# A change to a kernel

A Trainium2 kernel in raw Bass. Each change is traced through the code before it is run; then its result is given, and at the end why.

## The inputs

From the reference program:

~~~python
D_MODEL = 1024
BATCH = 1
SEQ = 256
DEPTH = 2
GRID_W = 64
CTX_LEN = 256
N_MIXERS = 2
N_HEADS = 16
HEAD_DIM = D_MODEL // N_HEADS
NA_KH = 8
NA_KW = 16
NA_QCB = NA_KW
NA_KCB = 2 * NA_KW
WA_KV_HEADS = 4
WA_GROUPS = N_HEADS // WA_KV_HEADS
WA_WINDOW = 128
WA_BLOCK = 128
D_FF = 2816
FFN_RES = 0.5
ROPE_BASE = 10000.0
N_MOD = 9
ALPHA = (2 * DEPTH) ** 0.25
BETA = (8 * DEPTH) ** -0.25
LN_EPS = 1e-5
NEG_INF = -1e30
N_NA_LAYERS = (DEPTH + 1) // 2
N_WA_LAYERS = DEPTH // 2
EPS = 1e-6
FFN_DIM = 1408
Q_BLOCK = 128
SB_HEADS = 4
SB_HEAD_DIM = 64
SB_WIDTH = SB_HEADS * SB_HEAD_DIM
ML_HEADS = 4
ML_HEAD_DIM = 128
ML_WIDTH = ML_HEADS * ML_HEAD_DIM
ML_CHUNK = 128
ML_CONV = 4
ML_FORGET_BIAS_LO = 3.0
ML_FORGET_BIAS_HI = 6.0
MLA_HEADS = 4
MLA_NOPE = 64
MLA_ROPE = 32
MLA_QK = MLA_NOPE + MLA_ROPE
MLA_V = 64
MLA_WIDTH = MLA_HEADS * MLA_V
MLA_Q_RANK = 256
MLA_KV_RANK = 128
ROPE_THETA = 10000.0
N_BRANCH = 3
N_IN = sum(w for _, w in SEGMENTS)
_drawn_inputs = setup_inputs
def setup_inputs(seed=0):
    out = dict(first_inputs(seed))
    for name, value in second_inputs(seed + 1).items():
        if name != "x":
            out[name + "_2"] = value
    return out
def setup_inputs(seed=0):
    import zlib
    import numpy as np
    out = dict(_drawn_inputs(seed))
    spreads = {}
    factors = {'b_mod': 4.81,
     'na_rpb': 8.0,
     'wa_sinks': 8.0,
     'ffn1_norm_2': 4.368,
     'mix_norm_2': 3.165,
     'ml_conv_b_2': 50.69,
     'ml_out_norm_2': 7.252,
     'mla_q_norm_2': 8.0,
     'mla_kv_norm_2': 8.0,
     'mla_q_gain_2': 8.0,
     'mla_k_gain_2': 8.0,
     'ffn2_norm_2': 5.486}
    for name, (base, spread) in spreads.items():
        noise = np.random.default_rng([zlib.crc32(name.encode()), seed]).standard_normal(out[name].shape)
        drawn = base * np.exp(spread * noise) if base else spread * noise
        out[name] = __import__('jax').numpy.asarray(drawn.astype(out[name].dtype))
    for name, factor in factors.items():
        out[name] = (out[name] * factor).astype(out[name].dtype)
    return out
~~~

## The kernel

This version passes the check below. Parts that the changes do not touch are left out, as marked.

~~~python
from contextlib import ExitStack
import numpy as np
import concourse.bass as bass
from concourse import mybir
P = 128
D = 1024
KC = D // P
S = 256
T2 = 2 * S
FF = 2816
HALF = FF // 2
FC = HALF // P
# ... lines 13 to 35 left out
class Tally:
# ... lines 37 to 45 left out
    def at(self, *label):
        label = label[0] if len(label) == 1 else label
        if (self.name, label) not in self.book:
            self.book.setdefault("missing", set()).add((self.name, label))
        return self.sem, self.book.get((self.name, label), 1)
def columns(*widths):
    at, out = 0, {}
# ... lines 53 to 73 left out
        at, n = cols[name]
# ... lines 75 to 152 left out
    for ph in phases.values():
        ph.u0 = u
        u += ph.n
    return phases
def build(nc, A, book):
# ... lines 158 to 169 left out
    banks = ctx.enter_context(nc.psum_tensor("banks", [P, 8, 512], F32))
# ... lines 171 to 262 left out
        at, n = cols[name]
        return table[:, at:at + n]
    def vec2(l, name, k=0, n=1):
        at = VEC2[name][0] + k
# ... lines 267 to 290 left out
    PE_, ACT_, DVE_, POOL_ = tally("pe_step"), tally("act_step"), tally("dve_step"), tally("pool_step")
# ... lines 292 to 311 left out
    def split_lo(dve, u, it=None, early=False):
        if u >= n_units or (it is None and u in split_early and not early):
            return
        n = unit_size[u]
        dve.wait_ge(hi_done, plus(u + 1, 2, it))
        dve.tensor_tensor(wlo[u % 2][:, 0:n], raw[u % 2][:, 0:n], whi[u % 2][:, 0:n].bitcast(F32),
                          ALU.subtract).then_inc(lo_done, 1)
# ... lines 319 to 331 left out
    def split_lo_piece(dve, u, piece):
# ... lines 333 to 340 left out
        else:
            ins.then_inc(*DVE_.up(("first half lo", u)))
    def split_lo_half(dve, u, piece):
# ... lines 344 to 348 left out
        else:
            ins.then_inc(*DVE_.up(("first half lo", u)))
    def sweep(e, ph, one, tail=0):
# ... lines 352 to 418 left out
    def first_latents_pe(pe, u, s):
        pe.wait_ge(*DVE_.at("first half lo", u))
# ... lines 421 to 432 left out
        u0, u1 = ph.u0, ph.u0 + 1
# ... lines 434 to 507 left out
    def start_loads(sp):
        def chunk(n):
# ... lines 510 to 520 left out
        chunk(0)
        load(sp, phases["L0.ffn0.in0"], 0, 0, None)
        residual(0)
        chunk(1)
        chunk(2)
        residual(1)
        chunk(3)
        load(sp, phases["L0.ffn0.in0"], 1, 1, None)
        chunk(4)
        residual(2)
        chunk(5)
        residual(3)
        chunk(6)
        chunk(7)
# ... lines 535 to 547 left out
    def start_units_pe(pe):
        def chunk(u, k):
# ... lines 550 to 561 left out
        for k in range(KC + SECOND_BEHIND):
            if k + SCALES_AHEAD < KC:
                scale_column_pe(pe, k + SCALES_AHEAD)
            if k < KC:
                pe.wait_ge(*DVE_.at("u", 0, k))
                chunk(0, k)
            if k == SECOND_BEHIND:
                start_unit(pe, 1)
            if k >= SECOND_BEHIND:
                chunk(1, k - SECOND_BEHIND)
    def start_vectors_dve(dve, n):
        at = VEC1["b_mod"][0] + n
# ... lines 574 to 578 left out
    def start_dve(dve):
# ... lines 580 to 584 left out
        for n in range(KC):
# ... lines 586 to 590 left out
            if n == 0:
                split_lo(dve, 0)
# ... lines 593 to 595 left out
            if n == 4:
                split_lo(dve, 1, early=True)
# ... lines 598 to 609 left out
        at = VEC1["b_mod"][0]
# ... lines 611 to 819 left out
    def norm_in_parts_dve(dve, s, gated_by, ready):
        u0 = out_of(s).u0
        split_lo(dve, u0 + 3)
# ... lines 823 to 868 left out
        split_lo(dve, u0 + 5, early=True)
# ... lines 870 to 884 left out
    def last_context_dve(dve, i, next_unit):
# ... lines 886 to 905 left out
        if i == 2:
# ... lines 907 to 910 left out
            split_lo(dve, next_unit)
# ... lines 912 to 932 left out
        u0 = out_of(s).u0
# ... lines 934 to 970 left out
        before = None if cc <= 4 else part
# ... lines 972 to 1061 left out
        u0 = phases[f"M{l}.z"].u0
# ... lines 1063 to 1092 left out
        at = VEC2[name][0]
# ... lines 1094 to 1127 left out
    def norm2_dve(dve, s, l, name, x_hi, x_lo):
        u = TAKES[s].u0 + 2
        dve.wait_ge(*ACT_.at("rstd", s))
        for cc in range(KC + 1):
            if cc == 3:
                first_z_dve(dve, l, 0)
                split_lo(dve, u)
# ... lines 1135 to 1160 left out
    seen, at = {}, 0
    for name, ph in phases.items():
# ... lines 1163 to 1165 left out
    WIDE = dict(hi=fhi, lo=flo, a=silu_a, full=hidden)
    NARROW = dict(hi=f2hi, lo=f2lo, a=silu_a2, full=hidden2)
    folded_seen, at = {}, 0
# ... lines 1169 to 1172 left out
        ph = phases[name]
# ... lines 1174 to 1184 left out
    def folded_in_dve(dve, name, s, buf):
        ph = phases[name]
        def one(u, i, it):
            f, g = seen[name] + u - ph.u0, folded_seen[name] + u - ph.u0
            if u == ph.u0:
                if s == 7:
                    split_lo(dve, u + 2)
# ... lines 1192 to 1198 left out
            if u == ph.u0 and s != 7:
                split_lo(dve, u + 2)
# ... lines 1201 to 1204 left out
            if it is not None or ph.u0 < u < ph.u0 + ph.n - 1:
                split_lo(dve, u + 2, it)
            dve.wait_ge(f_hi, plus(f + 1, 2, it))
            dve.tensor_tensor(buf["lo"][:, i, 0:S], buf["full"][:, u % 2, 0:S],
# ... lines 1209 to 1211 left out
        ph = phases[name]
# ... lines 1213 to 1227 left out
        ph = phases[name]
# ... lines 1229 to 1241 left out
    def ffn_in_dve(dve, name, T, buf):
        ph = phases[name]
        def one(u, i, it):
            f = seen[name] + u - ph.u0
            if (T == T2 or u == ph.u0) and (u > ph.u0 or name != "L0.ffn0.in1"):
                split_lo(dve, u + 1, it)
# ... lines 1248 to 1253 left out
            if T == S and (it is not None or u + 1 < ph.u0 + ph.n):
                split_lo(dve, u + 2, it)
            dve.wait_ge(f_hi, plus(f + 1, 2, it))
            dve.tensor_tensor(buf["lo"][:, i, 0:T], buf["full"][:, u % 2, 0:T],
# ... lines 1258 to 1263 left out
    def ffn_out_pe(pe, name, T, buf, s=None):
        ph, before = phases[name], seen[name.replace("out", "in")]
        for i in range(ph.n if s is None else 2):
            start_unit(pe, ph.u0 + i)
            for half in range(2):
                feature_major(pe, ph.u0 + i, half, range(FC), buf["hi"], buf["lo"], T,
                              arrived=(lambda k: (f_split, before + k + 1)) if i + half == 0 else None)\
                    .then_inc(product, 1)
        if s is not None:
            out_in_parts_pe(pe, ph, FC, buf["hi"], buf["lo"], s)
    def out_pe(pe, name, T, x_hi, x_lo, arrived, s=None):
        ph = phases[name]
# ... lines 1276 to 1289 left out
        ph = phases[name]
# ... lines 1291 to 1321 left out
            squares_act(act, s, T, last_evicted(ph), (KC - 1,))
    def out_dve(dve, name, T, gated_by, ready, s=None):
        ph = phases[name]
        for i in range(2 if s in (1, 2, 3, 4) else ph.n):
            u = ph.u0 + i
            if i or name not in ("M0.wo", "M1.wo"):
                split_lo(dve, u + 1)
            if (s in FOLDED or s in FIRST_FOLDED) and i:
                for cc in (2 * i - 2, 2 * i - 1):
                    folded_lo_dve(dve, s, cc) if s in FOLDED else first_lo_dve(dve, s, cc)
            for half in range(2):
                cc = 2 * i + half
                dve.wait_ge(product, 2 * u + half + 1)
                if ready is not None:
                    dve.wait_ge(*ready(cc))
                for kind, a, b in kinds(T):
                    ins = dve.scalar_tensor_tensor(h[:, cc, a:b], banks[:, bank(u, half), a:b], gated_by(cc, kind),
                                                   h[:, cc, a:b], ALU.mult, ALU.add)
                if half == 0 and i == ph.n - 1:
                    ins.then_inc(*DVE_.up(("half of last unit", ph.u0)))
            ins.then_inc(evicted, 1)
            if name in MOD_FIRST:
                for n in range(MODS_PER_UNIT[name]):
                    if name == "L0.ffn0.out0" and i == ph.n - 1 and n == 1:
                        split_lo(dve, u + 2)
                    mod_products(dve, MOD_FIRST[name] + MODS_PER_UNIT[name] * i + n)
            if name == "M0.ffn0.out0" and i == 0:
                rope_angles_dve(dve)
                rope_reduce_dve(dve, 0)
            if name == "M0.ffn0.out0" and i == 1:
                rope_reduce_dve(dve, 1)
        if s in (1, 2, 3, 4):
            norm_in_parts_dve(dve, s, gated_by, ready)
        if s in FOLDED or s in FIRST_FOLDED:
            for cc in (KC - 2, KC - 1):
                folded_lo_dve(dve, s, cc) if s in FOLDED else first_lo_dve(dve, s, cc)
            if s in FIRST_FOLDED:
                split_lo_piece(dve, TAKES[s].u0 + 1, 0)
                split_lo_piece(dve, TAKES[s].u0 + 1, 1)
            else:
                split_lo(dve, TAKES[s].u0 + 1, early=True)
    def gate1(s):
        return lambda cc, kind: vG[:, s, cc, kind:kind + 1]
    def block1_ffn(engine, e, tag, s, T):
        after = dict(s=s + 1, T=T)
        if engine == "pe":
            for half in range(2):
                ffn_in_pe(e, f"{tag}.in{half}", s, T, uhi, ulo)
                ffn_out_pe(e, f"{tag}.out{half}", T, WIDE, s + 1 if half and T == T2 else None)
            if T == S:
                means_pe(e, s + 1, T, last_evicted(phases[f"{tag}.out1"]))
        if engine == "act":
            for half in range(2):
                ffn_in_act(e, f"{tag}.in{half}", T, WIDE)
                if half and T == T2:
                    norm_in_parts_act(e, s + 1)
                else:
                    out_act(e, f"{tag}.out{half}", **(after if half else {}))
        if engine == "dve":
            for half in range(2):
                ffn_in_dve(e, f"{tag}.in{half}", T, WIDE)
                out_dve(e, f"{tag}.out{half}", T, gate1(s),
                        last_evicted(phases[f"{tag}.out0"]) if half else lambda cc: POOL_.at("h", s, cc),
                        s + 1 if half and T == T2 else None)
        if engine == "pool":
            for part in ("in0", "out0", "in1"):
                if f"{tag}.{part}" in MOD_FIRST:
                    mod_loads(e, f"{tag}.{part}")
            if T == T2:
                if s == 3:
                    window_load(e)
                norm_in_parts_pool(e, s + 1)
            else:
                sums_pool(e, s + 1, T, last_evicted(phases[f"{tag}.out1"]), True)
    def window_load(pool):
        pool.wait_ge(mod_done, 2 * (MOD_CHUNKS - KC))
        pool.dma_start(window_tables, A["const_wa"]).then_inc(window_loaded, 16)
    def score_bank(n, side):
        return 4 * ((n + 1) % 2) + side
    def scores_pe(pe, tag, steps, n):
# ... lines 1402 to 1407 stand in the diff
                    mm = pe.matmul(banks[:, score_bank(n, side), 0:steps[n]["n"]], t[q], t[k],
                                   start=(i == 0), stop=(i == 2))
                    if i == 2:
                        mm.then_inc(*PE_.up((tag, "scores", n)))
            return
        for side, t in enumerate(steps[n]["tiles"]):
            pe.matmul(banks[:, score_bank(n, side), 0:steps[n]["n"]], t["q"], t["k"], start=True, stop=True)\
                .then_inc(*PE_.up((tag, "scores", n)))
    def attention_pe(pe, tag, steps):
        def transposes(n):
            w = steps[n]["n"]
            if n >= 1:
                pe.wait_ge(*ACT_.at(tag, "probs_t", n - 1))
            for side in range(2):
                pe.wait_ge(*DVE_.at(tag, "probs", n, side))
                for j in range(w // P):
                    mm = pe.transpose(banks[:, 2 + side, j * P:(j + 1) * P], probs(n, side)[:, j * P:(j + 1) * P],
                                      ident)
                mm.then_inc(*PE_.up((tag, "transposed", n, side)))
        def values(n):
            t = steps[n]
            pe.wait_ge(*ACT_.at(tag, "probs_t", n))
            if t["first"] and t["group"] >= 2:
                pe.wait_ge(*DVE_.at(tag, "out", t["group"] - 2))
            last = t["n"] // P - 1
            for j in range(last + 1):
                for side, tile in enumerate(t["tiles"]):
                    p0, a = tile["at"]
                    mm = pe.matmul(banks[p0:p0 + HD, 6 + t["group"] % 2, a:a + P], tile["v"][j],
                                   probs_t(n, side, t["most"])[:, j * P:(j + 1) * P],
                                   start=(j == 0), stop=(j == last))
            mm.then_inc(*PE_.up((tag, "values", n)))
        N = len(steps)
        for n in range(N + 1):
            if n + 2 < N:
                scores_pe(pe, tag, steps, n + 2)
            if n < N:
                transposes(n)
            if n >= 1:
                values(n - 1)
    def exps_act(act, tag, steps, n):
        w = steps[n]["n"]
        for side, t in enumerate(steps[n]["tiles"]):
            i = 2 * (n % 2) + side
            act.wait_ge(*DVE_.at(tag, "max", n, 1 if t["added"] is None else side))
            if n >= 2:
                act.wait_ge(*PE_.at(tag, "transposed", n - 2, side))
            act.activation(probs(n, side)[:, 0:w], banks[:, score_bank(n, side), 0:w], ACT.Exp, scale=-1.0,
                           bias=small[:, i:i + 1], accum_out=small[:, 4 + i:5 + i])\
                .then_inc(*ACT_.up((tag, "exp", n)))
            if t["sink"] is not None:
                act.activation(small[:, 8 + i:9 + i], t["sink"], ACT.Exp, bias=small[:, i:i + 1])\
                    .then_inc(*ACT_.up((tag, "sink", n, side)))
    def attention_act(act, tag, steps, y_hi, begun):
        N = len(steps)
        for n in range(N + 2):
            if begun <= n < N:
                exps_act(act, tag, steps, n)
            if 1 <= n <= N:
                m = n - 1
                w = steps[m]["n"]
                if m >= 2:
                    act.wait_ge(*PE_.at(tag, "values", m - 2))
                for side in range(2):
                    act.wait_ge(*PE_.at(tag, "transposed", m, side))
                    act.copy(probs_t(m, side, steps[m]["most"])[:, 0:w], banks[:, 2 + side, 0:w])\
                        .then_inc(*ACT_.up((tag, "probs_t", m)))
            if n >= 2 and steps[n - 2]["last"]:
                t = steps[n - 2]
                act.wait_ge(*PE_.at(tag, "values", n - 2))
                w = t["width"]
                act.copy(y_hi[:, t["chunk"], 0:w], banks[:, 6 + t["group"] % 2, 0:w])\
                    .then_inc(*ACT_.up((tag, "out", t["group"])))
    def attention_max_dve(dve, tag, steps, n):
        i, b, w = 2 * (n % 2), score_bank(n, 0), steps[n]["n"]
        lowest, of_rest = small[:, i:i + 2], small[:, 120 + i:122 + i]
        tiles = steps[n]["tiles"]
        if tiles[0]["added"] is None:
            dve.tensor_reduce(lowest, banks[:, b:b + 2, 0:w], AX.X, ALU.min).then_inc(*DVE_.up((tag, "max", n, 1)))
            return
        if tag == "L0":
            dve.tensor_reduce(of_rest, banks[:, b:b + 2, S:w], AX.X, ALU.min).then_inc(*DVE_.up())
            dve.wait_ge(*DVE_.here())
        for side, t in enumerate(tiles):
            if t["added ready"] is not None:
                dve.wait_ge(*t["added ready"])
            if tag == "L0":
                part, floor = banks[:, b + side, 0:S], of_rest[:, side:side + 1]
            else:
                part, floor = banks[:, b + side, :].rearrange("p (a b) -> p a b", a=2), t["sink below"]
            dve.tensor_tensor_reduce(part, part, t["added"], 1.0, floor, ALU.add, ALU.min,
                                     lowest[:, side:side + 1]).then_inc(*DVE_.up((tag, "max", n, side)))
    def attention_dve(dve, tag, steps, y_hi, y_lo):
        N = len(steps)
        for n in range(N + 3):
# ... lines 1503 to 1508 stand in the diff
                total, inv = small[:, 4 + i:6 + i], small[:, 12 + i:14 + i]
                dve.wait_ge(*ACT_.at(tag, "exp", m))
                if steps[m]["tiles"][1]["sink"] is not None:
                    dve.wait_ge(*ACT_.at(tag, "sink", m, 1))
                    dve.tensor_tensor(total, total, small[:, 8 + i:10 + i], ALU.add).then_inc(*DVE_.up())
                    dve.wait_ge(*DVE_.here())
                dve.reciprocal(inv, total).then_inc(*DVE_.up())
                dve.wait_ge(*DVE_.here())
                for side, t in enumerate(steps[m]["tiles"]):
                    pr = probs(m, side)[:, 0:t["n"]]
                    dve.tensor_scalar(pr, pr, inv[:, side:side + 1], None, ALU.mult)\
                        .then_inc(*DVE_.up((tag, "probs", m, side)))
            if n >= 3 and steps[n - 3]["last"]:
                t = steps[n - 3]
                dve.wait_ge(*ACT_.at(tag, "out", t["group"]))
                w = t["width"]
                dve.tensor_tensor(y_lo[:, t["chunk"], 0:w], banks[:, 6 + t["group"] % 2, 0:w],
                                  y_hi[:, t["chunk"], 0:w].bitcast(F32), ALU.subtract)\
                    .then_inc(*DVE_.up((tag, "out", t["group"])))
    def step(tiles, **more):
        n = tiles[0]["n"]
        return dict(tiles=tiles, n=n, **more)
    def na_steps():
        steps = []
        for ck in range(KC):
            for t in range(4):
                k0 = 0 if t < 2 else S
                tiles = []
                for side in range(2):
                    hd, p0 = 2 * ck + side, HD * side
                    tiles.append(dict(
                        q=qT[p0:p0 + HD, ck, t * P:(t + 1) * P], k=kT[p0:p0 + HD, ck, k0:T2], n=T2 - k0,
                        added=na_bias[ck % 2][:, side, t * S:(t + 1) * S] if t < 2 else None, sink=None,
                        v=[vv[:, kt, hd * HD:(hd + 1) * HD] for kt in range(k0 // P, 4)], at=(p0, t * P)))
                    tiles[-1]["added ready"] = POOL_.at("bias", hd, t) if t < 2 else None
                steps.append(step(tiles, group=ck, chunk=ck, first=(t == 0), last=(t == 3), width=T2, most=T2))
        return steps
    def wa_steps():
        steps = []
        for ck in range(KC):
            for t in range(2):
                tiles = []
                for side in range(2):
                    hd = 8 * (ck // 4) + ck % 4 + 4 * side
                    kv, p0 = 2 * (ck // 4) + side, HD * side
                    rows, qs, ks = slice(p0, p0 + HD), slice(t * P, t * P + P), ck // 4
                    tiles.append(dict(
                        **{"q hi": split_hi_of(ck)[rows, qs], "q lo": split_lo_of(ck)[rows, qs],
                           "k hi": split_hi_of(KC + ks)[rows, :], "k lo": split_lo_of(KC + ks)[rows, :]}, n=T2,
                        added=(window_mask[:, P:5 * P].rearrange("p (a b) -> p a b", a=2) if t == 0 else
                               window_mask[:, 0:6 * P].rearrange("p (a b) -> p a b", a=2)[:, :, 0:S]),
                        sink=sinks[:, hd:hd + 1], **{"sink below": sinks_below[:, hd:hd + 1]},
                        v=[vv[:, kt, kv * HD:(kv + 1) * HD] for kt in range(4)], at=(p0, t * P)))
                    tiles[-1]["added ready"] = (mask_loaded, 16)
                steps.append(step(tiles, group=ck, chunk=ck, first=(t == 0), last=(t == 1), width=S, most=T2))
        return steps
    def qkv_pe(pe, tag, s, Tq):
        for what, T in (("q", Tq), ("k", T2)):
            ph = phases[f"{tag}.{what}"]
            first = 0
            if what == "q" and Tq == T2:
                first_two_units_pe(pe, ph, s)
                first = 2
            elif what == "q":
                first_latents_pe(pe, ph.u0, s)
                first = 1
            elif Tq == S:
                for k in range(KC):
                    pe.wait_ge(*DVE_.at("u", s, k, 1))
            for i in range(first, ph.n):
                start_unit(pe, ph.u0 + i)
                for half in range(2):
                    feature_major(pe, ph.u0 + i, half, range(KC), uhi, ulo, T).then_inc(product, 1)
                if tag == "L1" and what == "q" and i < 3:
                    wa_rope_pe(pe, (2 * i - 2, 2 * i - 1))
                if tag == "L1" and what == "k":
                    wa_rope_pe(pe, range(4, KC))
        ph = phases[f"{tag}.v"]
        for i in range(ph.n):
            u = ph.u0 + i
            start_unit(pe, u)
            for tile in range(4):
                if i == ph.n - 1:
                    before_v_tile_pe(pe, tag, tile)
                out = banks[:, bank(u, tile // 2), (tile % 2) * 256:(tile % 2) * 256 + 256]
                mm = token_major(pe, u, out, tile, 0, 256, uhi, ulo)
                if tile % 2:
                    mm.then_inc(product, 1)
        before_v_tile_pe(pe, tag, 4)
    def before_v_tile_pe(pe, tag, tile):
        if tag == "L0":
            if tile == 0:
                scores_pe(pe, tag, na_steps(), 0)
            if tile == 2:
                pe.wait_ge(evicted, phases["L0.v"].u0 + 3)
                scores_pe(pe, tag, na_steps(), 1)
            return
# ... lines 1606 to 1612 stand in the diff
            scores_pe(pe, tag, wa_steps(), 1)
    def qkv_act(act, tag, Tq):
        for what, T, dst, scale in (("q", Tq, qT, -HD ** -0.5), ("k", T2, kT, 1.0)):
            ph = phases[f"{tag}.{what}"]
            ahead = tag == "L1" and what == "q"
            for i in range(ph.n):
                u = ph.u0 + i
                if i == 0 or not ahead:
                    split_hi(act, u + 1)
                if ahead and i < ph.n - 1:
                    split_hi(act, u + 2)
                if ahead and i == 2:
                    context_norm_act(act, 4, range(4, KC))
                for half in range(2):
                    act.wait_ge(product, 2 * u + half + 1)
                    ins = act.activation(dst[:, 2 * i + half, 0:T], banks[:, bank(u, half), 0:T], ACT.Copy, scale=scale)
                ins.then_inc(evicted, 1)
                if tag == "L1" and what == "k":
                    rotated_hi_act(act, range(4))
                if ahead and i < 2:
                    context_norm_act(act, 4, range(2 * i, 2 * i + 2))
        ph = phases[f"{tag}.v"]
        for i in range(ph.n):
# ... lines 1636 to 1642 stand in the diff
                if tag == "L1" and half:
                    act.wait_ge(mod_done, 2 * (MOD_CHUNKS - KC))
                    exps_act(act, tag, wa_steps(), 0)
                act.wait_ge(product, 2 * u + half + 1)
# ... lines 1647 to 1653 stand in the diff
        for what in "qkv":
# ... lines 1655 to 1661 stand in the diff
                if name == "L0.q" and i >= 2:
                    for n in range(2):
                        mod_products(dve, MOD_FIRST[name] + 2 * (i - 2) + n)
                if name in MODS_PER_UNIT:
                    for n in range(MODS_PER_UNIT[name]):
                        mod_products(dve, MOD_FIRST[name] + MODS_PER_UNIT[name] * i + n)
                if name == "L1.q":
# ... lines 1669 to 1674 stand in the diff
        ph = phases[f"{tag}.v"]
        e.wait_ge(evicted, ph.u0 + ph.n)
    def split_hi_of(j):
        return q_parts[:, j, S:T2] if j < KC else k_parts[:, j - KC + 2, 0:T2]
    def split_lo_of(j):
        return q_parts[:, j, 0:S] if j < KC else k_parts[:, j - KC, 0:T2]
    def rotated_full(j):
        return qT[:, j, 0:S] if j < KC else kT[:, j - KC, 0:T2]
    def rotated_hi_act(act, chunks):
        for j in chunks:
            act.wait_ge(*DVE_.at("rotated", j))
            act.copy(split_hi_of(j), rotated_full(j)).then_inc(*ACT_.up(("rotated hi", j)))
    def rotated_lo_dve(dve, chunks):
        for j in chunks:
            dve.wait_ge(*ACT_.at("rotated hi", j))
            dve.tensor_tensor(split_lo_of(j), rotated_full(j), split_hi_of(j).bitcast(F32), ALU.subtract)\
                .then_inc(*DVE_.up(("rotated lo", j)))
    def rope_chunk(j):
        return qT[:, j, 0:S] if j < KC else kT[:, j - KC, 0:S]
    def wa_rope_pe(pe, chunks):
        for j in chunks:
            pe.wait_ge(evicted, phases["L1.q"].u0 + j // 2 + 1)
            if j >= 4:
                pe.wait_ge(*DVE_.at("rotated", j - 4))
            if j == 2:
                pe.wait_ge(*DVE_.at("centred", 4, KC - 1, 1))
            pe.matmul(banks[:, 4 + j % 4, 0:S], c("rope_perm"), rope_chunk(j), start=True, stop=True)\
                .then_inc(*PE_.up(("swapped", j)))
    def wa_rope_dve(dve, units_done):
        chunks = {3: range(4), 4: range(4, KC), 5: (8, 9)}.get(units_done, ())
        for j in chunks:
            x = rope_chunk(j)
            t = sums[:, j % 2, 0:S]
            dve.wait_ge(window_loaded, 16)
            dve.wait_ge(*PE_.at("swapped", j))
            dve.tensor_tensor(t, banks[:, 4 + j % 4, 0:S], c("rope_sin"), ALU.mult).then_inc(*DVE_.up())
# ... lines 1711 to 1717 stand in the diff
            for side in range(2):
                pool.dma_start(na_bias[ck % 2][:, side, :], A["na_rpb"][2 * ck + side])\
                    .then_inc(bias_loaded[ck % 2][side], 16)
        load_pair(0)
        load_pair(1)
        mask = c("na_mask").rearrange("p (o c) -> p o c", o=1).to_broadcast([P, S // GRID_W, GRID_W])
        for ck in range(KC):
            for t in range(2):
                for side in range(2):
                    if t == 0:
                        pool.wait_ge(bias_loaded[ck % 2][side], 16 * (ck // 2 + 1))
                    if ck >= 2:
                        pool.wait_ge(*DVE_.at("L0", "probs", 4 * ck - 5 + 2 * t + side, 1))
                    bias = na_bias[ck % 2][:, side, t * S:(t + 1) * S].rearrange("p (r c) -> p r c", c=GRID_W)
                    pool.tensor_tensor(bias, mask, bias, ALU.subtract).then_inc(*POOL_.up(("bias", 2 * ck + side, t)))
            if 1 <= ck < KC - 1:
                pool.wait_ge(*DVE_.at("L0", "max", 4 * (ck - 1) + 1, 1))
                load_pair(ck + 1)
    Z_KV, Z_CONV, Z_CQ, Z_OSIG, Z_MLV = 3, 4, 8, 9, 11
    def z_evicted(e, l, i):
        e.wait_ge(evicted, phases[f"M{l}.z"].u0 + i + 1)
    def early(l, k):
        return 2 * ((phases[f"M{l}.z"].u0 + 11) % 2) + k
    def late(l, k):
        return 2 * ((phases[f"M{l}.z"].u0 + 12) % 2) + k
    def slot(n, w=8):
        return small[:, 16 + 8 * n:16 + 8 * n + w]
    LF, CUM, FTOT, R_, M_, RMAX, NEGM, EXPARG, EXPS, DEN, RDEN, SS, MNEW, ABS = 0, 1, 2, 3, 4, 5, 6, 7, 9, 11, 13, 14, 15, 16
    QSCALE = 17
    def tc(ap):
        return ap.rearrange("p (t c) -> p t c", t=2)
    sT, w_buf, n_buf = squares, scaled, sums
    def flat(t):
        return t[:].rearrange("p a b -> p (a b)")
    def blocks(ap):
        return ap.rearrange("p (j s) -> p j s", s=P)
    def spread(ap, n):
        return ap.rearrange("p (j o) -> p j o", o=1).to_broadcast([P, n, P])
    def heads(ap):
        return ap.rearrange("p (h t) -> p h t", t=S)
    def over_heads(ap):
        rows = ap.shape[0]
        return ap.rearrange("p (o t) -> p o t", o=1).to_broadcast([rows, 4, S])
    bank_row = banks[:].rearrange("p b n -> p (b n)")
    v_bank = bank_row[:, 6 * 512 + S:7 * 512 + S]
    def sb_bufs(r):
        def pair(ap):
            return ap.rearrange("p (a b) -> p a b", a=2)
        buffers = ((squares[:, :, 0:384], sums[:, :, 0:384], scaled[:, :, 0:384]),
                   (full_u[:, :, 0:384], pair(raw[0][:, KC * 256:FC * 256]), pair(raw[1][:, KC * 256:FC * 256])))
        return banks[:, 4 + 2 * r:6 + 2 * r, 0:384], *buffers[r]
    def sb_z_pe(pe, l, r):
        z_evicted(pe, l, 1)
        for hh in range(2):
            rows = slice(HD * hh, HD * hh + HD)
            pe.matmul(banks[:, 4 + 2 * r + hh, 0:256], sbk[rows, r, 0:P], sbq[rows, r, :], start=True, stop=True)
        for hh in range(2):
            rows = slice(HD * hh, HD * hh + HD)
            mm = pe.matmul(banks[:, 4 + 2 * r + hh, 256:384], sbk[rows, r, P:S], sbq[rows, r, P:S],
                           start=True, stop=True)
        mm.then_inc(*PE_.up(("sb z", l, r)))
    def sb_later_pe(pe, l, r):
        log_keep = sb_bufs(r)[2]
        pe.wait_ge(*DVE_.at("sb keep", l, r))
        for hh in range(2):
            pe.matmul(banks[:, 4 + 2 * r + hh, 0:384], c("tri_strict"), log_keep[:, hh, 0:384], start=True, stop=True)
            mm = pe.matmul(banks[:, 4 + 2 * r + hh, P:S], c("ones"), log_keep[:, hh, 256:384],
                           start=False, stop=True, skip_group_check=True)
        mm.then_inc(*PE_.up(("sb later", l, r)))
    def sb_out_pe(pe, l, r):
        w = sb_bufs(r)[3]
        z_evicted(pe, l, 2)
        pe.wait_ge(*DVE_.at("sb w", l, r))
        out = [banks[HD * hh:HD * hh + HD, 4 + 2 * r, :] for hh in range(2)]
        head = [sbv[:, :, (2 * r + hh) * HD:(2 * r + hh + 1) * HD] for hh in range(2)]
        for hh in range(2):
            pe.matmul(out[hh][:, 0:S], head[hh][:, 0], w[:, hh, 0:256], start=True, stop=True)
        for hh in range(2):
            mm = pe.matmul(out[hh][:, P:S], head[hh][:, 1], w[:, hh, 256:384],
                           start=False, stop=True, skip_group_check=True)
# ... lines 1798 to 2287 left out
        ph = phases[f"M{l}.z"]
# ... lines 2289 to 2360 left out
        ph = phases[f"M{l}.z"]
# ... lines 2362 to 2439 left out
    def mix_dve(dve, l):
        ph = phases[f"M{l}.z"]
        for i in range(ph.n):
            u = ph.u0 + i
            if i > 1:
                split_lo(dve, u + 1)
# ... lines 2446 to 2504 left out
        split_lo(dve, phases[f"M{l}.merge"].u0 + 1)
        ml_y_dve(dve, l, 1)
        ml_y_lo_dve(dve, l, 0)
        split_lo(dve, phases[f"M{l}.merge"].u0 + 2)
# ... lines 2509 to 2511 left out
        ph = phases[f"M{l}.ffn0.out0"]
# ... lines 2513 to 2556 left out
        ph = phases[f"M{l}.merge"]
# ... lines 2558 to 2578 left out
        ph = phases[f"M{l}.merge"]
# ... lines 2580 to 2597 left out
    def merged_dve(dve, l, g):
        for half in range(2):
# ... lines 2600 to 2602 left out
            dve.tensor_tensor(mlo[:, 2 * g + half, :], gated[:, half, 0, :],
                              mhi[:, 2 * g + half, :].bitcast(F32), ALU.subtract)\
                .then_inc(*DVE_.up(("merged lo", l, 2 * g + half)))
    def merge_dve(dve, l):
        ph = phases[f"M{l}.merge"]
        for i in range(ph.n):
            u, g, j = ph.u0 + i, i // 4, i % 4
            if i > 1:
                split_lo(dve, u + 1)
# ... lines 2612 to 2616 left out
            if g:
                dve.wait_ge(*DVE_.at("merged lo", l, 2 * g - 1))
# ... lines 2619 to 2630 left out
        ph = phases[f"M{l}.merge"]
# ... lines 2632 to 2643 left out
        ph = phases["M1.ffn1.out0"]
# ... lines 2645 to 2656 left out
        for name, ph in phases.items():
# ... lines 2658 to 2660 left out
    def _(pe):
# ... lines 2662 to 2671 left out
        attention_pe(pe, "L1", wa_steps())
# ... lines 2673 to 2675 left out
        for l in range(2):
# ... lines 2677 to 2681 left out
            out_pe(pe, f"M{l}.wo", S, mhi, mlo, lambda k: DVE_.at("merged lo", l, k))
# ... lines 2683 to 2695 left out
        attention_act(act, "L1", wa_steps(), uhi, 1)
# ... lines 2697 to 2724 left out
        attention_dve(dve, "L1", wa_steps(), uhi, ulo)
# ... lines 2726 to 2840 left out
def kernel(**inputs):
# ... lines 2842 to 2854 left out
    assert not book.get("missing"), book["missing"]
    result = run_bass_kernel_spmd(nc, [arrays], core_ids=[0]).results[0]["out"]
    return np.asarray(result).transpose(2, 1, 0).reshape(1, S, D)
~~~

## The check

Each version is built for the chip and then run in the instruction-level simulator with its race detector on. The run must end, and the outputs must be finite and agree with the reference within bounds. A version can fail by a data race, a semaphore race, a deadlock, NaN or inf, wrong values, a read of memory that it has not written, or a refusal by the build. The simulator fills memory that was never written with NaN and refuses most reads of bytes that still belong to an earlier tile.

## Change 1, to the kernel above

~~~diff
--- before.py
+++ after.py
@@ -1402,6 +1402,9 @@
         if n >= 2:
             pe.wait_ge(*ACT_.at(tag, "exp", n - 2))
         if tag == "L1":
+            ck = steps[n]["chunk"]
+            pe.wait_ge(*DVE_.at("rotated lo", KC + ck // 4))
+            pe.wait_ge(*DVE_.at("rotated lo", ck))
             parts = (("q hi", "k hi"), ("q hi", "k lo"), ("q lo", "k hi"))
             for i, (q, k) in enumerate(parts):
                 for side, t in enumerate(steps[n]["tiles"]):
@@ -1503,6 +1506,8 @@
             if n < N:
                 dve.wait_ge(*PE_.at(tag, "scores", n))
                 attention_max_dve(dve, tag, steps, n)
+            if tag == "L1" and n == 0:
+                rotated_lo_dve(dve, (*range(1, KC), KC + 1))
             if 1 <= n <= N:
                 m = n - 1
                 i = 2 * (m % 2)
@@ -1606,7 +1611,7 @@
         if tile == 1:
             wa_rope_pe(pe, (8, 9))
         if tile == 3:
-            pe.wait_ge(*DVE_.at("rotated lo", 9))
+            pe.wait_ge(*DVE_.at("rotated", 9))
             scores_pe(pe, tag, wa_steps(), 0)
         if tile == 4:
             pe.wait_ge(evicted, phases["L1.v"].u0)
@@ -1636,7 +1641,7 @@
             u = ph.u0 + i
             split_hi(act, u + 1)
             if tag == "L1":
-                rotated_hi_act(act, range(4, KC))
+                rotated_hi_act(act, range(4, KC + 1))
             for half in range(2):
                 if tag == "L0" and i == ph.n - 1:
                     exps_act(act, tag, na_steps(), half)
@@ -1647,7 +1652,7 @@
                 ins = act.copy(vv[:, 2 * half:2 * half + 2, i * 256:(i + 1) * 256],
                                banks[:, bank(u, half), :].rearrange("p (t n) -> p t n", t=2))
                 if tag == "L1" and half == 0:
-                    rotated_hi_act(act, (8, 9))
+                    rotated_hi_act(act, (9,))
             ins.then_inc(evicted, 1)
     def qkv_dve(dve, tag):
         done = 0
@@ -1655,7 +1660,7 @@
             name = f"{tag}.{what}"
             ph = phases[name]
             for i in range(ph.n):
-                if i == 0 or name != "L1.q":
+                if name != "L1.v" and (i == 0 or name != "L1.q"):
                     split_lo(dve, ph.u0 + i + 1)
                 if name == "L1.q" and i < 2:
                     split_lo(dve, ph.u0 + i + 2)
@@ -1669,6 +1674,8 @@
                     last_context_dve(dve, i, ph.u0 + 4)
                 if tag == "L1":
                     wa_rope_dve(dve, done)
+                if name == "L1.v":
+                    split_lo(dve, ph.u0 + i + 1)
                 done += 1
             vectors_after(dve, name)
     def qkv_done(e, tag):
@@ -1711,7 +1718,8 @@
             dve.tensor_tensor(x, x, c("rope_cos"), ALU.mult).then_inc(*DVE_.up())
             dve.wait_ge(*DVE_.here())
             dve.tensor_tensor(x, x, t, ALU.add).then_inc(*DVE_.up(("rotated", j)))
-        rotated_lo_dve(dve, {4: range(4), 5: range(4, KC + 2)}.get(units_done, ()))
+            if j == KC:
+                rotated_lo_dve(dve, (0, KC))
     def bias_pool(pool):
         pool.wait_ge(mod_done, MODS_BEFORE_ATTENTION)
         def load_pair(ck):
~~~

### Trace

1. Hunks in order.
- `scores_pe`, tag L1: two added PE waits, on `("rotated lo", KC + ck // 4)` and `("rotated lo", ck)`.
- `attention_dve`: at n == 0, after the max, `rotated_lo_dve` for chunks 1..7 and 9.
- `before_v_tile_pe`, tile 3: the wait becomes `("rotated", 9)` instead of `("rotated lo", 9)`.
- `qkv_act`: `rotated hi` of chunk 8 moves before the half loop. Chunk 9 stays after half 0.
- `qkv_dve`: for L1.v, `split_lo(ph.u0 + i + 1)` moves behind `wa_rope_dve`.
- `wa_rope_dve`: the low parts of 0 and 8 are made inside the loop at j == 8. The old calls after the loop go.
The buffers are qT, kT, q_parts, k_parts and wlo. The banks are 0, 1, 4 and 5. The semaphores are dve_step, act_step, lo_done and hi_done.

2. Unit counts. L1.q has 8 chunks at two per unit, so 4 units (done 0..3). L1.k has chunks 8 and 9, so one unit (done 4). v has 4 KV heads × 64 = 256 columns, so one unit (done 5). `wa_rope_dve` therefore takes 0..3 at done 3, 4..7 at done 4, and 8, 9 at done 5. `j == KC` is true exactly once, in the v unit.

3. Is each low part made exactly once, under the awaited label? `rotated_lo_dve(dve, (0, KC))` gives 0 and 8. `(*range(1, KC), KC + 1)` gives 1..7 and 9. That is all ten, none twice. PE asks for `ck` in 0..7 and for 8 + ck//4, which is 8 or 9. Every label has a maker, so `book["missing"]` gains nothing from them.

4. Does the new DVE order in the v unit cycle with ACT? DVE makes `("rotated", 8)`, then `("rotated lo", 0)`, which waits for ACT's `rotated hi` 0. That comes from `rotated_hi_act(act, range(4))` in the k unit, earlier in ACT's stream. Next, lo 8 waits for hi 8. ACT makes it in `rotated_hi_act(act, range(4, KC + 1))`, which waits only for rotated 4..8. Rotated 4..7 come at done 4, and rotated 8 is issued just before these low parts. DVE then goes on to j = 9. No cycle here.

5. Does PE reach swap 8 without ACT's v eviction? `wa_rope_pe(pe, (8, 9))` runs at tile 1, waits for `evicted` at L1.q.u0 + 5 (the k unit's eviction), and for rotated 4 and 5, which free banks 4 and 5. Tile 0 needs v's weights. Their low half is `split_lo(k.u0 + 1)` in the k iteration, which remains because its name is not L1.v. ACT now sits at hi 8 before `act.wait_ge(product, 2 * u + half + 1)`, but PE needs nothing from that eviction before swap 8. It closes.

6. Could the later `split_lo(v.u0 + 1)` starve someone? It waits for `hi_done`, raised by ACT's `split_hi(act, u + 1)` at the start of v, before the rotated-hi waits. Unit order on lo_done is kept: v's split in the k iteration, the following unit's split here, with no other split between in the printed lines. The consumer is the following unit, which PE starts after attention. The write to wlo only moves later, so its free-buffer condition is not weakened.

7. First scores. PE at tile 3 waits for rotated 9. Chunk 9's swap read bank 5 in its first DVE instruction; the sum carrying label 9 follows `dve.wait_ge(*DVE_.here())`. Chunk 8's read of bank 4 is earlier. `score_bank(0, side)` is 4 and 5, so both reads are finished before the scores write.
Are the operands ready? Step 0 has ck = 0: `q hi`, `q lo` of 0 and `k hi`, `k lo` of 8. The waits on lo 8 and lo 0 cover the low writes, and each DVE low operation began after `dve.wait_ge(*ACT_.at("rotated hi", j))`, so the ACT high writes are covered transitively. Numerically lo 0 < lo 8 < rotated 9 on dve_step, and one engine raises this counter in its own order, so no foreign increment can meet these waits.

8. Score 1 at tile 4 uses banks 0 and 1 after `evicted` ≥ L1.v.u0, the k unit's eviction. It also has chunk 0 (two steps per chunk), so its new waits are already met.

9. The tight point is ACT's second v half. It runs `exps_act(act, tag, wa_steps(), 0)`, which waits for both maxima of step 0. DVE reaches `attention_max_dve` at n = 0 after the moved split, then makes the remaining low parts. The max precedes them, so exp 0 does not wait for them. Lo 9 needs hi 9, which ACT makes after half 0's copy, before this exp. Hi 9 needs rotated 9, issued in the v unit after lo 8. All are already behind both engines. No cycle.
The mask wait `(mask_loaded, 16)` now comes before most low parts. The DMA that raises it is in left-out lines. The printed lines show no dependence of that load on `rotated lo`, so it remains an unseen risk.

10. Later scores. At attention n = 0, PE issues step 2 (ck = 1), waiting for exp 0, lo 8 and lo 1. Lo 1 is made by DVE at n = 0 after max 0, and that needs only ACT hi 1. DVE at n = 1 waits for scores 1, already issued by PE before the attention loop, then makes probs 0, which PE's `transposes(0)` needs. Middle: step 8 has ck = 4 and waits for lo 9 and lo 4, both from n = 0. Last: step 15 has ck = 7 and waits for lo 9 and lo 7. All close.

11. Do attention writes overwrite a source that a late low part reads? Those read qT[:, 1..7, 0:S], kT[:, 1, 0:T2] and the high parts. ACT's early writes are `probs`, which takes no tag and coexists with qT and kT in L0, where `na_steps` uses them directly as operands. `small` holds only statistics. The write to uhi at `("out", 0)` needs values of step 1, and so probs 1, which DVE makes after the low parts. By DVE's order and that chain it follows them. The definitions of q_parts, k_parts and window_mask are left out; an overlap of the mask with qT or kT cannot be decided from the printed lines.

12. Same-engine hazards. For chunk 9, the late subtract reads kT that DVE wrote, but only after hi 9, which itself waited for rotated 9 to complete. The same holds for 1..7. At j == 8 the inserted subtracts write q_parts and k_parts, while j = 9 uses kT chunk 1 and sums[:, 1]; they are disjoint by index. The Trainium skill says that DRAIN alone does not make a same-engine read-after-write safe; the round trip through ACT supplies the semaphore.
The new subtracts have the old operands, dtypes and shapes and touch no PSUM, so no new bank conflict or illegal operand arises.

13. Weighing. All ten low parts are made once, each score step waits for its own pair, and the order across DVE, ACT and PE has no cycle in the printed lines. The riskiest new access is PE's read of `q lo` and `q hi` of chunks 1..7 while DVE is still making the low parts. `pe.wait_ge(*DVE_.at("rotated lo", ck))` closes it, with DVE's own wait on `rotated hi`. What remains is the unseen mask load and aliasing. The forecast is a pass.

Verdict before the run: it passes the check (chance of passing: 86 in 100).

### Result

The version passed the check. It also gave the right result on a Trainium2 chip.

## Why change 1 passed

A near version failed with a data race:

~~~text
PsumBankConflict: PSUM bank conflict (core 0): PE WRITE(banks) and the earlier DVE READ(banks) both use PSUM bank 5, partitions 0-31, and nothing orders them: the earlier instruction is DVE instruction #1168 and engine PE is only synchronized with DVE instructions through #1167.
Prior Instruction I-21183 : DVE TensorTensor wait:S[pe_step]>=194 out=[dt.float32@sums_set+512:[[1024, 128], [1, 256]]] in=[dt.float32@banks_set+2560:[[4096, 128], [1, 256]], dt.float32@mod_slot_set+256:[[2048, 128], [1, 256]]] op=AluOpType.mult  update:S[dve_step]++1
[cut]
~~~

From that version to this one:

~~~diff
--- before.py
+++ after.py
@@ -1612,4 +1612,5 @@
             wa_rope_pe(pe, (8, 9))
         if tile == 3:
+            pe.wait_ge(*DVE_.at("rotated", 9))
             scores_pe(pe, tag, wa_steps(), 0)
         if tile == 4:
~~~

The fragile place is PSUM bank 5. `wa_rope_pe` puts chunk 9's swap in bank `4 + 9 % 4` = 5, and DVE reads it in `dve.tensor_tensor(t, banks[:, 4 + j % 4, 0:S], c("rope_sin"), ALU.mult)`. The first scores write banks 4 and 5, as `score_bank(0, side)` gives.

The change makes the low parts of chunks 0 and 8 at `if j == KC:`, before chunk 9's read. The two new waits in `scores_pe`, on low parts 8 and 0, therefore say nothing about that read. Only `pe.wait_ge(*DVE_.at("rotated", 9))` does: its increment sits on chunk 9's last addition, which follows a `here` wait.

The near version lacked just that line. Its message names a DVE read at `banks_set+2560`, which is 5 × 512, with `op=AluOpType.mult` and output `sums_set+512`. That matches chunk 9's first multiply, #1168. PE was synchronized only through #1167, likely the low part of chunk 8, issued just before. In the kernel before the change, `pe.wait_ge(*DVE_.at("rotated lo", 9))` covered the same read.

The PSUM skill page states the rule: two engines must not use the same bank and quadrant at once. The message reports the missing order.

The trace in hindsight. Step 7 decided it: it places chunk 9's swap in bank 5, the first scores in banks 4 and 5, and closes the pair by the wait on `rotated` 9. The near version's message confirms that pair. Step 13 ranked the reads of the high and low query parts of chunks 1 to 7 as riskiest; those are ordered by their own waits, but the near run shows bank 5 as the place that breaks. Steps 9 and 11 left open the mask load and the placement of `q_parts`, `k_parts` and `window_mask`; the pass settles both for this version in the simulator, and the chip run gave the right result. Step 11 on `probs` and step 6 on the wlo buffer also rested partly on left-out lines.

To carry over. When a wait is replaced by finer waits on earlier results of the same engine, check what else the old wait ordered, in particular that engine's reads of the PSUM banks about to be overwritten.
